# A change to a kernel

A Trainium2 kernel in Tile. Each change is traced through the code before it is run; then its result is given, and at the end why.

## The inputs

From the reference program:

~~~python
D_MODEL = 1024
BATCH = 1
SEQ = 512
DEPTH = 1
GRID_W = 64
CTX_LEN = 256
H_RET = 4
RET_DK = 128
RET_DV = 128
RET_W = H_RET * RET_DV
H_GDN = 4
GDN_DK = 128
GDN_DV = 128
GDN_W = H_GDN * GDN_DV
SHORT_CONV = 3
CHUNK = 128
ROPE_BASE = 10000.0
N_STATE = 2 * RET_W + 2 * GDN_W + 4 * H_GDN
N_QUERY = 2 * RET_W + 2 * GDN_W + 2 * D_MODEL
N_IN = N_STATE + N_QUERY
N_EXPERTS = 64
TOP_K = 8
N_GROUPS = 8
TOPK_GROUPS = 4
D_EXPERT = 256
D_SHARED = 256
ROUTED_SCALE = 2.5
EXPERT_BLOCK = 128
EPS = 1e-6
D_MIX = D_MODEL
CONV_CH = D_MIX // 2
CONV_WIDTH = 31
N_HEADS = 8
HEAD_DIM = (D_MIX - CONV_CH) // N_HEADS
ATTN_W = N_HEADS * HEAD_DIM
NA_ROWS = 8
NA_COLS = 16
QB_W = 16
KB_W = 32
N_EXPERTS_2 = 16
D_EXPERT_2 = 2048
EC_FACTOR = 2
N_MOD = 6
NEG_INF = -1e30
W_IN_COLS = 2 * CONV_CH + 3 * ATTN_W
_drawn_inputs = setup_inputs
def setup_inputs(seed=0):
    out = dict(first_inputs(seed))
    for name, value in second_inputs(seed + 1).items():
        if name != "x":
            out[name + "_2"] = value
    return out
def setup_inputs(seed=0):
    import zlib
    import numpy as np
    out = dict(_drawn_inputs(seed))
    spreads = {}
    factors = {'norm_mix_post': 3.65,
     'norm_ffn_post': 5.486,
     'ret_gn_w': 4.362,
     'gdn_norm_w': 4.1,
     'ctx_2': 3.268,
     'b_mod_2': 4.5,
     'norm_mix_g_2': 8.0,
     'conv_b_2': 8.0,
     'conv_ln_g_2': 8.0,
     'conv_ln_b_2': 8.0,
     'rpb_2': 8.0,
     'norm_ffn_g_2': 8.0}
    for name, (base, spread) in spreads.items():
        noise = np.random.default_rng([zlib.crc32(name.encode()), seed]).standard_normal(out[name].shape)
        drawn = base * np.exp(spread * noise) if base else spread * noise
        out[name] = jnp.asarray(drawn.astype(out[name].dtype))
    for name, factor in factors.items():
        out[name] = (out[name] * factor).astype(out[name].dtype)
    return out
~~~

## The kernel

This version passes the check below. Parts that the changes do not touch are left out, as marked.

~~~python
import itertools
from contextlib import ExitStack
from types import SimpleNamespace
import numpy as np
import concourse.bass as bass
import concourse.tile as tile
from concourse import mybir
from concourse._compat import with_exitstack
F32 = mybir.dt.float32
F32R = mybir.dt.float32r
BF = mybir.dt.bfloat16
I32 = mybir.dt.int32
U32 = mybir.dt.uint32
AF = mybir.ActivationFunctionType
OP = mybir.AluOpType
AX = mybir.AxisListType
PSUM = bass.MemoryType.PSUM
DRAM = bass.MemoryType.DRAM
P = 128
D = 1024
ND = 8
NX = 512
NC_ = 256
# ... lines 24 to 27 left out
NE, FE, CAP, XB = 64, 256, 128, 96
FIRST = 4
FALLING = ((1, 192), (3, 128), (4, 104), (4, 96), (4, 88), (4, 80), (4, 76), (8, 72), (8, 64), (8, 56), (8, 48), (4, 40))
ROOM = [CAP] * FIRST + [c for n, c in FALLING for _ in range(n)]
BLOCKS = [(r, lo, min(c - lo, CAP)) for r, c in enumerate(ROOM) for lo in range(0, c, CAP)]
C_ID, C_UI, C_LI, C_US, C_LS, C_ONE, C_IOTA = range(7)
N_SQ = 7
O_POS = N_SQ * 128
O_NM = O_POS + 8
O_LS8 = O_NM + 4 * 32
O_TOK = O_LS8 + 64
O_ROOM = O_TOK + 4
O_END = O_ROOM + 64
O_COS, O_SIN, O_DF, O_DB = 0, 4 * 64, 4 * 64 + 4 * 128, 4 * 64 + 5 * 128
def make_consts():
    p = np.arange(128)[:, None]
    f = np.arange(128)[None, :]
    sq = np.zeros((N_SQ, 128, 128), np.float32)
    sq[C_ID] = p == f
    sq[C_UI] = p <= f
    sq[C_LI] = p >= f
    sq[C_US] = p < f
    sq[C_LS] = p > f
    sq[C_ONE] = 1.0
    sq[C_IOTA] = f + 0 * p
    tok = np.arange(NX)
    inv = (10000.0 ** (-np.arange(32, dtype=np.float32) / np.float32(32))).astype(np.float32)
    ang = np.concatenate([(tok // 64).astype(np.float32)[:, None] * inv,
                          (tok % 64).astype(np.float32)[:, None] * inv], axis=-1)
    cos = np.cos(ang).astype(np.float32).reshape(4, 128, 64).transpose(1, 0, 2).reshape(128, 256)
    sin = np.sin(ang).astype(np.float32)
    sin = np.concatenate([-sin, sin], axis=-1).reshape(4, 128, 128).transpose(1, 0, 2).reshape(128, 512)
    i = np.arange(128, dtype=np.float32)
    pos = np.zeros((128, 8), np.float32)
    pos[:, 0] = 127 - i
    pos[:, 1] = i
    pos[:, 2] = i + 1
    pos[:, 3] = 128 - i
    pos[:, 4] = 128.0
    pos[:, 5] = i
    pos[:, 6] = [NE - e + (FIRST - e) * 2 ** 17 if e < FIRST else NE - e for e in range(128)]
    room = np.broadcast_to(np.array(ROOM, np.float32), (128, NE))
    nm = np.zeros((128, 4, 32), np.float32)
    for n in range(4):
        b0 = min(max(16 * n - 8, 0), 32)
        for q in range(128):
            gp, r, c8 = q // 64, (q // 8) % 8, q % 8
            qc = 16 * n + 8 * gp + c8
            c0 = min(max(qc - 8, 0), 48)
            for w in range(32):
                kc = b0 + w
                nm[q, n, w] = 0.0 if c0 <= kc < c0 + 16 else -1e30
    ls8 = np.broadcast_to(np.tril(np.ones((8, 8), np.float32), -1).reshape(1, 64), (128, 64))
    tok = i[:, None] + 128.0 * np.arange(4, dtype=np.float32)[None]
    kept = np.concatenate([sq.transpose(1, 0, 2).reshape(128, N_SQ * 128), pos, nm.reshape(128, 128), ls8, tok, room], axis=1)
    first = np.concatenate([cos, sin, np.maximum(f - p, 0), np.maximum(p - f, 0)], axis=1)
    return kept.astype(np.float32), first.astype(np.float32)
R_C, R_CC, R_GMIX, R_GFFN, R_CONV, R_RGN, R_GGN = 0, 8, 16, 24, 32, 68, 72
R_C2, R_CC2, R_GMIX2, R_GFFN2, R_CB2, R_LNG, R_LNB = 76, 84, 92, 100, 108, 112, 116
NE2, FE2, CAP2 = 16, 2048, 64
BIG = float(1 << 20)
NW = 4
# ... lines 90 to 95 stand in the diff
        self.nc = tc.nc
        self.cp = ctx.enter_context(tc.tile_pool(name="cp", bufs=1))
        self.wp = ctx.enter_context(tc.tile_pool(name="wp", bufs=NW))
        self.up = ctx.enter_context(tc.tile_pool(name="up", bufs=1))
        self.pp = ctx.enter_context(tc.tile_pool(name="pp", bufs=8, space=PSUM))
        self.dp = ctx.enter_context(tc.tile_pool(name="dp", bufs=1, space=DRAM))
        self.uid = 0
        self.chains = []
    def nm(self, s):
        self.uid += 1
        return f"{s}_{self.uid}"
    @staticmethod
    def shaped(v, shape):
        if len(shape) == 2:
            return v.rearrange("p (a b) -> p a b", a=shape[0])
        if len(shape) == 3:
            return v.rearrange("p (a b c) -> p a b c", a=shape[0], b=shape[1])
        if len(shape) == 4:
            return v.rearrange("p (a b c d) -> p a b c d", a=shape[0], b=shape[1], c=shape[2])
        return v
    def ps(self, *shape):
        t = self.pp.tile([P, 512], F32, tag="b", name=self.nm("ps"))
        if not shape:
            return t
        return self.shaped(t[:, :int(np.prod(shape))], shape)
    def u(self, *shape, dt=F32, parts=P, name="u"):
        n = int(np.prod(shape))
        words = (n + 1) // 2 if dt == BF else n
        for tag, size, bufs in CLASSES:
            if words <= size:
                break
        else:
            raise ValueError(shape)
        t = self.up.tile([P, size * (2 if dt == BF else 1)], dt, tag=tag, bufs=bufs, name=self.nm(name))
        return self.shaped(t[:parts, :n], shape)
    def wload(self, src):
        t = self.wp.tile([P, 2048], F32, tag="w", name=self.nm("w"))
        n = int(np.prod(src.shape[1:]))
        v = self.shaped(t[:, :n], tuple(src.shape[1:]))
        self.nc.sync.dma_start(v, src)
        return v
    def wrows(self, name, r0, n):
        return self.wload(self.a[name][r0:r0 + n * P].rearrange("(k p) f -> p k f", p=P))
    def wcols(self, name, c0, n):
        return self.wload(self.a[name][:, c0:c0 + n].rearrange("(k p) f -> p k f", p=P))
    def dump(self, name, ap, *idx):
        if name in self.dbg:
            d = self.dbg[name]
            self.nc.sync.dma_start(d[idx] if idx else d, ap)
    def rsqrt(self, x, n, name="rs"):
        nc = self.nc
        y, si, t = self.u(n, name=name), self.u(n, dt=I32, name="rqi"), self.u(n, name="rqu")
        nc.vector.tensor_scalar(si, x.bitcast(I32), 1, None, op0=OP.logical_shift_right)
        nc.vector.tensor_scalar(y.bitcast(I32), si, -1.0, float(0x5F3759DF), op0=OP.mult, op1=OP.add)
        nc.vector.tensor_mul(t, y, y)
        nc.vector.scalar_tensor_tensor(t, t, -0.5, x, op0=OP.mult, op1=OP.mult)
        nc.vector.scalar_tensor_tensor(y, t, 1.5, y, op0=OP.add, op1=OP.mult)
# ... lines 153 to 168 left out
    def acc_mm(self, ps, pairs):
        n = len(pairs)
        for i, (l, r) in enumerate(pairs):
            self.nc.tensor.matmul(ps, l, r, start=(i == 0), stop=(i == n - 1))
    def transposes(self, ps, srcs, parts=P):
        for i, s in enumerate(srcs):
            self.nc.tensor.transpose(ps[:, i], s, self.ident[:parts, :parts])
    def start(self, *gens):
        self.chains += gens
# ... lines 178 to 184 left out
    def dense(self, ps, pairs, every=2):
# ... lines 186 to 197 left out
    def setup(self):
# ... lines 199 to 206 left out
        self.pos = self.cst[:, O_POS:O_NM]
# ... lines 208 to 229 left out
        brow, ps = self.u(512, name="brow"), self.ps()
# ... lines 231 to 274 left out
    def normed_T(self, tiles, A, B, name, perm=False):
        return self.feat_T(self.normed(tiles), A, B, name, perm)
    def normed(self, tiles):
# ... lines 278 to 280 left out
        for t, x in enumerate(tiles):
            y = self.u(D, name="xs")
            nc.vector.tensor_scalar(y, x, rs[:, t:t + 1], None, op0=OP.mult)
            xs.append(y)
# ... lines 285 to 297 left out
    def feat_T(self, xs, A, B, name, perm=False):
# ... lines 299 to 301 left out
        for k in range(ND):
# ... lines 303 to 311 left out
            views.append(big[:, k % per])
# ... lines 313 to 327 left out
        for i, _ in enumerate(self.mod_part("w_mod", 0, cm, mcol, 0, 3)):
# ... lines 329 to 374 left out
        tiles = [(2048, "a")]
# ... lines 376 to 390 left out
    def w_split(self, n, wait):
        for _ in range(wait):
            yield
        if n < len(self.w_groups) and n not in self.w_ready:
# ... lines 395 to 397 left out
            for h in (range(2) if j == 2 else (0,)):
                src = w[:, 4 * h:4 * h + 4] if j == 2 else w[:, :, j * P:(j + 1) * P]
                res.append(self.split(src, (4, 256) if j == 2 else (ND, P), self.nc.gpsimd, "ws"))
# ... lines 401 to 404 left out
        for _ in self.w_split(n, 0):
# ... lines 406 to 411 left out
        ps = self.ps()[:, :n]
# ... lines 413 to 415 left out
        ps = self.ps()[:, :n]
        self.dense(ps, self.three([(w[0][:, k], w[1][:, k]) for k in range(ND)], x), 6 if n == NX else 12)
        return ps
    def gates_ab(self):
        nc = self.nc
        w = self.w_next()[0]
        sb = self.u(NT, parts=16, name="abT")
# ... lines 423 to 434 left out
        be, la, g, gl, eg, egl, et, neg = [new(n) for n in ("be", "la", "g", "gl", "eg", "egl", "et", "neg")]
# ... lines 436 to 438 left out
        nc.vector.tensor_scalar(be, be, 1.0, None, op0=OP.add)
# ... lines 440 to 468 left out
    def gdn_feats(self, g):
# ... lines 470 to 474 left out
        for j in range(2):
            w = self.w_next()[0]
            px, pc = self.feat3(w, self.hx, NX), self.feat3(w, self.hc, NC_)
            self.start(self.gdn_k(g, j, px, pc))
        g.Vx, g.Vc = self.u(2, 4, P, name="gV"), self.u(2, 2, P, name="gV")
        g.Vt = lambda h, n: g.Vx[:, h, n] if n < 4 else g.Vc[:, h, n - 4]
        for j in range(2):
            w = self.w_next()[0]
            px, pc = self.feat3(w, self.hx, NX), self.feat3(w, self.hc, NC_)
            self.start(self.gdn_v(g, j, px, pc))
        for j in range(2):
            self.start(self.gdn_q(g, j, self.feat3(self.w_next()[0], self.hx, NX)))
    def conv_silu(self, parts, ct):
# ... lines 488 to 490 left out
        for ps, n in parts:
# ... lines 492 to 495 left out
            ts.append(t)
        yield
        ths = []
        for t, (_, n) in zip(ts, parts):
            th = self.u(n, name="cvh")
            nc.scalar.activation(th, t, AF.Tanh, scale=0.5)
            ths.append(th)
# ... lines 503 to 508 left out
    def to_rows(self, ts, dsts, scale=1.0):
        pts = []
        for t, d in zip(ts, dsts):
# ... lines 512 to 514 left out
            pts.append(pt)
# ... lines 516 to 518 left out
    def unit_rows(self, dsts, scale):
# ... lines 520 to 522 left out
        for d in dsts:
            cols.append(c)
# ... lines 525 to 539 left out
    def to_cols(self, srcs, dsts):
        pts = []
        for s in srcs:
            pt = self.ps(s.shape[1], P)
            self.transposes(pt, [s[:, i] for i in range(s.shape[1])])
            pts.append(pt)
# ... lines 546 to 549 left out
    def gdn_k(self, g, j, px, pc):
        ts = yield from self.conv_silu([(px, NX), (pc, NC_)], 4 + 2 * g.p + j)
# ... lines 552 to 559 left out
    def gdn_v(self, g, j, px, pc):
        ts = yield from self.conv_silu([(px, NX), (pc, NC_)], 8 + 2 * g.p + j)
        yield from self.to_rows(ts, [g.Vx[:, j], g.Vc[:, j]], 0.5)
        g.v += 1
    def gdn_q(self, g, j, px):
        nc = self.nc
        ts = yield from self.conv_silu([(px, NX)], 2 * g.p + j)
# ... lines 567 to 589 left out
    def gdn_decay(self, g, h):
# ... lines 591 to 597 left out
        for ns in groups:
# ... lines 599 to 601 left out
            pks.append(pk)
        yield
        for pk, ns in zip(pks, groups):
            k = self.u(len(ns), P, name="KK")
            nc.scalar.copy(k, pk)
            KK.append(k)
        for dirn, lm_c, rhs_c, gr in ((0, C_LS, C_UI, groups), (1, C_LI, C_US, groups), (1, C_US, C_LI, groups[:1])):
# ... lines 609 to 615 left out
            for ns in gr:
# ... lines 617 to 619 left out
                pss.append(ps)
            yield
            es = []
            for ps, ns in zip(pss, gr):
                e = self.u(len(ns), P, name="E")
                nc.scalar.activation(e, ps, AF.Exp)
                es.append(e)
# ... lines 627 to 638 left out
    def gdn_chain(self, g):
# ... lines 640 to 646 left out
        for h in range(2):
            for n in range(4):
                self.dump("gdn_o", o[:, 4 * h + n], 2 * g.p + h, slice(n * P, n * P + P))
# ... lines 650 to 658 left out
    def gdn_scan(self, g):
# ... lines 660 to 671 left out
        for step in range(6):
# ... lines 673 to 688 left out
            for i, (d, h) in enumerate(ch):
                n = n_(d)
                R = g.Rx[d][:, 4 * h + n] if n < 4 else g.Rc[d][:, 2 * h + n - 4]
# ... lines 692 to 734 left out
    def out_gate(self, g):
        nc = self.nc
        gz = self.u(2, NX, name="gz")
        for j in range(2):
# ... lines 739 to 741 left out
            g.z.append(gz[:, j])
# ... lines 743 to 756 left out
        ps = self.feat3(self.w_next()[0], self.hx, NX)
        t = self.u(NX, name="gsp")
        nc.scalar.activation(t, ps, AF.Tanh, scale=0.5)
        nc.gpsimd.dma_start(self.gsp[2 * dt_ + br], t)
    def gdn_inverse(self, g):
        nc, Lx, Lc = self.nc, g.Lx, g.Lc
        q = lambda i: slice(32 * i, 32 * i + 32)
# ... lines 764 to 773 left out
        for _ in range(3):
# ... lines 775 to 790 left out
        def part(Ls, nI, d, b0, out):
            L = Ls[d]
            bs = slice(b0, b0 + nI)
            R, X = self.u(nI, P, name="R"), self.u(nI, 64, name="X")
            nc.gpsimd.memset(R, 0.0)
            nc.gpsimd.memset(X, 0.0)
# ... lines 797 to 799 left out
            if d == 0:
                nc.gpsimd.tensor_copy(X[q(0), :, 0:32], Tc[q(0), bs])
                nc.gpsimd.tensor_copy(X[q(1), :, 32:64], Tc[q(1), bs])
            else:
                nc.gpsimd.tensor_copy(X[q(2), :, 0:32], Uc[q(2), bs])
                nc.gpsimd.tensor_copy(X[q(3), :, 32:64], Uc[q(3), bs])
# ... lines 806 to 829 left out
            if d == 0:
                for m in range(2):
                    neg(R[q(2 * m), :, q(2 * m + 1)], p2[q(2 * m)])
                neg(X[q(1), :, 0:32], p2[q(1)])
            else:
                for m in range(2):
                    neg(R[q(2 * m + 1), :, q(2 * m)], p2[q(2 * m + 1)])
                neg(X[q(2), :, 32:64], p2[q(2)])
            yield
            p3 = self.ps(nI, 64)
            for i in range(nI):
                rhs = X[0:64, i] if d == 0 else R[0:64, i, 0:64]
# ... lines 842 to 848 left out
            for i in range(nI):
# ... lines 850 to 852 left out
                else:
                    nc.tensor.matmul(p4[64:128, i], X[64:128, i], Pd[64:128, i], start=True, stop=True,
# ... lines 855 to 861 left out
        parts = [part(Ls, nI, d, b0 + nI * d, out) for Ls, nI, b0, out in ((Lc, 4, 16, g.Rc), (Lx, 8, 0, g.Rx))
                 for d in range(2)]
        live = []
        while parts or live:
            if parts:
                live.append(parts.pop(0))
            live = [x for x in live if next(x, self) is not self]
            yield
    def ret_consts(self):
# ... lines 871 to 888 left out
        for d in range(2):
            s = slice(4 * d, 4 * d + 4)
            for i, pc in enumerate((d, 2 + d, 4)):
                nc.scalar.activation(self.rw[:, i, s], self.lg[:, s], AF.Exp, scale=self.pos[:, pc:pc + 1])
# ... lines 893 to 902 left out
    def ret_feats(self, r):
# ... lines 904 to 909 left out
        for what, ts in (("k", 6), ("v", 6), ("q", 4)):
            w = self.w_next()
            for t in range(ts):
                x, o = (self.hx, t) if t < 4 else (self.hc, t - 4)
                ps = self.ps()[:, :256]
                o = slice(o * P, o * P + P)
                self.dense(ps, self.three([[v[:, o] for v in x[k]] for k in range(ND)],
                                          [[v[:, k % 4] for v in w[k // 4]] for k in range(ND)]), 12)
                if what == "v" or t >= 4:
                    X, C = (r.Vx, r.Vc) if what == "v" else (r.Kx, r.Kc)
                    nc.scalar.copy(X[:, :, t] if t < 4 else C[:, :, t - 4], ps.rearrange("p (h e) -> p h e", h=2))
                else:
                    self.rope(ps, t, (r.Kx if what == "k" else r.Qx)[:, :, t])
    def ret_chain(self, r):
# ... lines 924 to 929 left out
        for h in range(2):
# ... lines 931 to 936 left out
            for i in range(0, 5, 2):
                ns = [[order[d][j] for j in range(i, min(i + 2, 5))] for d in range(2)]
                vws = []
                for d in range(2):
                    for n in ns[d]:
                        vw = self.u(P, name="vw")
                        nc.vector.tensor_scalar(vw, r.Vt(h, n), self.rw[:, 0, 4 * d + hh:][:, :1], None, op0=OP.mult)
                        vws.append(vw)
# ... lines 945 to 981 left out
            for n in range(4):
                self.dump("ret_o", oh[:, n], hh, slice(n * P, n * P + P))
# ... lines 984 to 993 left out
        for i in range(8):
            nc.vector.tensor_scalar(o[:, i], o[:, i], mv[:, i, 0:1], rs[:, i:i + 1], op0=OP.subtract, op1=OP.mult)
        yield
        yield from self.gated(r, o, 0, 0)
    def mix_out(self):
        nc = self.nc
        mT, parts = [self.u(2, NX, name="mT") for _ in range(4)], []
        raw = [[self.wrows(n, 256 * i, 2) for i in range(2)] for n in ("w_gdn_out", "w_ret_out")]
        for br in (1, 0):
# ... lines 1003 to 1011 left out
            for dt_ in range(8):
# ... lines 1013 to 1018 left out
                else:
# ... lines 1020 to 1024 left out
                    if dt_ % 2:
                        hi, lo = self.split(mT[dt_ // 2], (2, NX), name="mp")
                        parts += [(hi[:, j], lo[:, j]) for j in range(2)]
        return parts
    def mix_rows(self):
        nc, mcol = self.nc, self.mcol
        gb = self.load_bcast("norm_mix_post")
        G = self.bcast_row(mcol[:, 16:24, 0], "G1")
        self.tick()
        nc.gpsimd.tensor_scalar(gb, gb, 0.5, None, op0=OP.mult)
        nc.gpsimd.tensor_mul(G, G, gb)
        A = self.mod_cols(self.col[:, R_GFFN:R_GFFN + 8], mcol, 4, 0, "f1")
        rows = [G]
        for cols, n in ((A, "Ar"), (mcol[:, 24:32, 0], "Br")):
            rows.append(self.bcast_row(cols, n))
            self.tick()
        return rows
    def square_split(self, raw, hf, wait):
        if hf == 0:
            self.wsq = [[], []]
        for w in raw:
            for _ in range(wait):
                yield
            hi, lo = self.split(w[:, :, hf * 512:hf * 512 + 512], (2, 512), self.nc.gpsimd, "wq")
            self.wsq[hf] += [(hi[:, j], lo[:, j]) for j in range(2)]
    def square_mm(self, x, raw, step):
        for hf in range(2):
            while len(self.wsq[hf]) < ND:
                self.tick()
            if hf == 0:
                self.start(self.square_split(raw, 1, 2))
            for t in range(4):
                ps = self.ps()
                self.dense(ps, self.three([[v[:, t * P:(t + 1) * P] for v in x[k]] for k in range(ND)], self.wsq[hf]), 6)
                step(t, hf, ps)
    def phase_b(self):
        nc, a, cp, mcol, mT = self.nc, self.a, self.cp, self.mcol, self.mT
        self.h2d = self.dp.tile([NX, D], F32, name="h2d")
        self.acc = self.dp.tile([NX, D], F32, name="acc")
        self.x1 = [self.u(D, name="xr") for _ in range(4)]
        for t in range(4):
            nc.scalar.dma_start(self.x1[t], a["x"][t * P:(t + 1) * P])
        G, Ar, Br = self.rows1
        self.route_setup()
        hT, mixed = [None] * 4, [[self.u(2, name="ss")] for _ in range(4)]
        def step(t, hf, ps):
            m = self.u(512, name="mx")
            nc.scalar.activation(self.u(512, name="junk2"), ps, AF.Square, scale=0.5, accum_out=mixed[t][0][:, hf:hf + 1])
            nc.vector.tensor_mul(m, ps, G[:, hf * 512:hf * 512 + 512])
            mixed[t].append(m)
            if hf:
                hT[t] = self.u(ND, P, name="h2T")
                self.start(self.to_experts(t, mixed[t], Ar, Br, hT[t]))
        self.square_mm(mT, self.wo, step)
        self.xg = [self.u(D, name="xg") for _ in range(4)]
        for t in self.xg:
            nc.gpsimd.memset(t, 0.0)
        wsh = self.wcols("w_sh_gate", 0, 256), self.wcols("w_sh_up", 0, 256), self.wrows("w_sh_down", 0, 2)
        raw = {e: self.expert_loads(e, e) for e in range(EARLY)}
        st = {}
# ... lines 1085 to 1096 stand in the diff
                self.slots(FIRST if b < FIRST else b + 4)
            while nxt < min(n, b + 4) and nxt in self.table:
                st[nxt] = self.ex_gather(nxt)
                nxt += 1
            while nl < min(n, b + 1 + AHEAD):
                r, lo, _ = BLOCKS[nl]
                if lo == 0:
                    raw[r] = self.expert_loads(r if r < FIRST else self.expert_at(nl - FIRST), r)
                nl += 1
            if b == 0:
                ws[0] = self.expert_split(raw.pop(0))
            if b < n:
                cur = ws[BLOCKS[b][0]]
                st[b]["wd"] = cur[2]
                if b + 1 < n and BLOCKS[b + 1][1] == 0:
                    r = BLOCKS[b + 1][0]
                    ws[r] = self.expert_split(raw.pop(r))
                self.ex_gu(st[b], cur[0], 0)
            if b > 0:
                self.ex_hT(st[b - 1])
            if b < n:
                self.ex_gu(st[b], cur[1], 1)
            if b + 1 < n:
                self.ex_T(st[b + 1])
# ... lines 1121 to 1126 stand in the diff
                gb = self.load_bcast("norm_ffn_post")
                G = self.bcast_row(mcol[:, 40:48, 0], "G2")
                nc.gpsimd.tensor_mul(G, G, gb)
        wkv = [self.wcols("w_in_2", 1536 + 256 * i, 256) for i in range(2)]
        self.overflow()
        wkv += [self.wcols("w_in_2", 1536 + 256 * i, 256) for i in (2, 3)]
        ys = [self.u(D, name="moe") for _ in range(4)]
        for t in range(4):
            nc.sync.dma_start(ys[t], self.acc[t * P:(t + 1) * P])
            self.dump("moe1", ys[t], slice(t * P, t * P + P))
        self.x2 = self.x1
        self.hp = []
        self.start(self.to_mixer(ys, G))
        self.kv_done = False
        self.w_stream("w_in_2", [(c + 256 * i + P * j, "a") for i in range(2) for j in range(2) for c in (512, 0)] +
                      [(c + 256 * i, m) for i in range(2) for c, m in ((1024, "c"), (1536, "c"), (2048, "r"))], 3)
        for i in range(3):
            self.w_fetch(i)
        self.ctx2_kv(wkv)
        for n in range(2):
            for _ in self.w_split(n, 0):
                pass
        self.kv_done = True
        self.drain()
    def to_mixer(self, ys, G):
        nc, mcol = self.nc, self.mcol2
        st = []
        for p in range(2):
            ss = self.u(2, name="ss")
            for i in range(2):
                nc.scalar.activation(self.u(D, name="junk"), ys[2 * p + i], AF.Square, accum_out=ss[:, i:i + 1])
            st.append(ss)
        for p in range(2):
            nc.vector.tensor_scalar(st[p], st[p], 1.0 / D, EPS, op0=OP.mult, op1=OP.add)
            rs, ss = self.rsqrt(st[p], 2), self.u(2, name="ss")
            for i in range(2):
                y, x = ys[2 * p + i], self.x2[2 * p + i]
                nc.vector.scalar_tensor_tensor(y, y, rs[:, i:i + 1], G, op0=OP.mult, op1=OP.mult)
                (nc.vector if i else nc.gpsimd).tensor_add(x, x, y)
                self.dump("x2", x, slice((2 * p + i) * P, (2 * p + i) * P + P))
                nc.scalar.activation(self.u(D, name="junk"), x, AF.Square, accum_out=ss[:, i:i + 1])
            st[p] = ss
            yield
        for p in range(2):
            nc.vector.tensor_scalar(st[p], st[p], 1.0 / D, EPS, op0=OP.mult, op1=OP.add)
            rs = self.rsqrt(st[p], 2)
            for i in range(2):
                t = 2 * p + i
                if i:
                    nc.scalar.activation(ys[t], self.x2[t], AF.Copy, scale=rs[:, i:i + 1])
                else:
                    nc.vector.tensor_scalar(ys[t], self.x2[t], rs[:, i:i + 1], None, op0=OP.mult)
            yield
        while not self.kv_done:
            yield
        B, self.hp = mcol[:, 0:8, 0], []
        for k in range(ND):
# ... lines 1184 to 1192 left out
            self.hp.append((hi[:, k % 2], lo[:, k % 2]))
    def to_experts(self, t, mixed, Ar, Br, hT):
# ... lines 1195 to 1201 left out
        for hf in range(2):
            h = slice(hf * 512, hf * 512 + 512)
# ... lines 1204 to 1213 left out
        self.dump("h2", mix, slice(t * P, t * P + P))
# ... lines 1215 to 1225 left out
        ps = self.ps()
        lg = ps[:, :NE]
        self.acc_mm(lg, [(hT[:, k], self.wr[:, k]) for k in range(ND)])
        yield
        yield from self.route(t, lg)
    def rows_T(self, tiles, bigs, name, wait):
# ... lines 1232 to 1241 left out
        for _ in range(wait):
            yield
        for k in range(ND):
            if k % per == 0:
                bigs.append(self.u(per, n * P, name=name))
# ... lines 1247 to 1250 left out
    def route_setup(self):
# ... lines 1252 to 1262 left out
        nc.vector.tensor_copy(self.sconst[:, :, 0], self.pos[:, 5:6].to_broadcast([P, 4]))
# ... lines 1264 to 1269 left out
        self.room = self.u(NE, parts=NE, name="room")
        nc.scalar.dma_start(self.room, a["consts"][:NE, O_ROOM:])
        self.ready = self.routed = 0
        self.sorted, self.table = False, {}
    def route(self, t, lg):
# ... lines 1275 to 1296 left out
        nc.vector.tensor_reduce(keep, gt, axis=AX.X, op=OP.add)
        nc.vector.tensor_scalar(keep, keep, 4.0, None, op0=OP.is_lt)
# ... lines 1299 to 1305 left out
        nc.vector.tensor_scalar(self.selb[:, t], sel, -2e30, None, op0=OP.is_lt)
        nc.vector.tensor_scalar(sel, sel, -2e30, None, op0=OP.is_lt)
        yield
        pp = self.ps()
        self.acc_mm(pp[:, :NE], [(self.mk[:, 1], self.selb[:, i]) for i in range(t)] + [(self.mk[:, 0], self.selb[:, t])])
        wts, ws = self.wts[:, t], self.u(1, name="ws")
        nc.vector.tensor_mul(wts, sc, sel)
        nc.vector.tensor_reduce(ws, wts, axis=AX.X, op=OP.add)
# ... lines 1314 to 1328 left out
    def slot_mm(self, ps, G, aux):
        self.acc_mm(ps[:, 0:3], [(G[:, t], self.sconst[:, t]) for t in range(4)])
        self.acc_mm(ps[:, 3:6], [(G[:, t], aux[:, t]) for t in range(4)])
# ... lines 1332 to 1343 left out
        for _ in self.slots_steps(b0):
            pass
    def slots_steps(self, b0):
# ... lines 1347 to 1350 left out
        ps = self.shaped(bank[:, :6 * n], (n, 6))
        for i in range(n):
            G.append(self.u(4, P, dt=BF, name="G"))
# ... lines 1354 to 1388 left out
    def expert_loads(self, e, r):
        a, e = self.a, slice(e, e + 1) if isinstance(e, int) else bass.ds(e, 1)
# ... lines 1391 to 1395 left out
    def ex_gather(self, b, table=None):
# ... lines 1397 to 1399 left out
        self.nc.gpsimd.indirect_dma_start(out=xg, out_offset=None, in_=self.h2d,
                                          in_offset=bass.IndirectOffsetOnAxis(ap=idx, axis=0),
# ... lines 1402 to 1405 left out
        for raw, eng in zip(w, lo):
            hi, low = self.split(raw, (4, FE), eng, name="we")
            out += [(hi[:, k], low[:, k]) for k in range(4)]
        return out
    def ex_T(self, s):
        nc, c = self.nc, s["c"]
        s["xT"] = []
        for h in range(2):
            pt = self.ps(4, c)
            self.transposes(pt, [s["xg"][:, (4 * h + k) * P:(4 * h + k + 1) * P] for k in range(4)], c)
            hi, lo = self.split(pt, (4, c), name="xT")
            s["xT"] += [(hi[:, k], lo[:, k]) for k in range(4)]
    def ex_gu(self, s, w, i):
        nc, c = self.nc, s["c"]
        if i == 0:
            s["ps"] = self.ps(2, FE)[:c]
        self.dense(s["ps"][:, i], self.three(s["xT"], w), ND)
        if i == 1:
            h = s["h"] = self.u(FE, name="eh")[:c]
            nc.scalar.activation(h, s["ps"][:, 0], AF.Silu)
            nc.vector.tensor_mul(h, h, s["ps"][:, 1])
    def ex_hT(self, s):
        nc, c = self.nc, s["c"]
        pt = self.ps(2, c)
        self.transposes(pt, [s["h"][:, k * P:(k + 1) * P] for k in range(2)], c)
        s["hT"] = self.u(2, c, name="ehT")
        nc.vector.tensor_copy(s["hT"], pt)
    def ex_down(self, s):
        nc, c = self.nc, s["c"]
        y = self.u(D, name="ey")[:c]
        for hf in range(2):
            ps = self.ps()[:c]
            self.acc_mm(ps, [(s["hT"][:, k], s["wd"][k][:, hf * 512:(hf + 1) * 512]) for k in range(2)])
            if hf == 0:
                nc.scalar.activation(y[:, 0:512], ps, AF.Copy, scale=s["sw"])
            else:
                nc.vector.tensor_scalar(y[:, 512:], ps, s["sw"], None, op0=OP.mult)
        nc.gpsimd.indirect_dma_start(out=self.acc, out_offset=bass.IndirectOffsetOnAxis(ap=s["idx"], axis=0),
                                     in_=y, in_offset=None, bounds_check=NX - 1, oob_is_err=False, compute_op=OP.add)
    def shared(self, hT, wg, wu, wd):
        nc = self.nc
        hs = self.u(2, NX, name="hsh")
        for t in range(4):
            for _ in range(16):
                if self.ready <= t:
                    self.tick()
            for j in range(2):
                ps = self.ps(2, P)
                for i, w in enumerate((wg, wu)):
                    self.dense(ps[:, i], [(w[:, k, j * P:(j + 1) * P], hT[t][:, k]) for k in range(ND)], 8)
                h = hs[:, j, t * P:(t + 1) * P]
                nc.scalar.activation(h, ps[:, 0], AF.Silu)
                nc.vector.tensor_mul(h, h, ps[:, 1])
        for t in range(4):
            y = self.u(D, name="ysh")
            for hf in range(2):
                ps = self.ps()
# ... lines 1463 to 1470 stand in the diff
        key, place = self.u(1, parts=NE, name="okey"), self.u(1, parts=NE, name="oplace")
        keys, R = self.u(NE, parts=NE, name="okeys"), self.u(FIRST + NE, parts=NE, name="orank")
        nc.gpsimd.memset(R, 0.0)
        nc.scalar.copy(self.cnt, pc[:NE, 0:1])
        nc.vector.scalar_tensor_tensor(key, pc[:NE, 0:1], float(2 * NE), self.pos[:NE, 6:7], op0=OP.mult, op1=OP.add)
        nc.vector.tensor_copy(keys, pc[:NE, NE:2 * NE])
        yield
        pT, wT = self.u(NX, parts=NE, name="pmT"), self.u(NX, parts=NE, name="wT")
        kr = self.ps()
        nc.tensor.transpose(kr[:NE, 0:NE], self.pos[:NE, 6:7].to_broadcast([NE, NE]), self.ident[:NE, :NE])
        nc.vector.scalar_tensor_tensor(keys, keys, float(2 * NE), kr[:NE, 0:NE], op0=OP.mult, op1=OP.add)
        nc.vector.tensor_scalar(keys, keys, key, None, op0=OP.is_gt)
        nc.vector.tensor_reduce(place, keys, axis=AX.X, op=OP.add)
        nc.vector.tensor_scalar(R[:, 1:NE + 1], self.sq(C_IOTA)[:NE, 0:NE], place, None, op0=OP.is_equal)
        room = self.u(1, parts=NE, name="oroom")
        nc.vector.tensor_mul(keys, R[:, 1:NE + 1], self.room)
        nc.vector.tensor_reduce(room, keys, axis=AX.X, op=OP.add)
        nc.vector.tensor_copy(R[:, FIRST:FIRST + 1], R[:, FIRST + 1:FIRST + 2])
        for src, dst in ((self.pm, pT), (self.wts, wT)):
            pt = self.ps()
            for t in range(4):
                nc.tensor.transpose(pt[:NE, t * P:(t + 1) * P], src[:, t], self.ident)
            nc.scalar.copy(dst, pt[:NE])
            yield
        nb = len(BLOCKS) - FIRST
        Rs = R[:, FIRST:NE + 1]
        four = self.u(NE // 4, parts=NE, name="four")
        Rp = R[:, FIRST:].rearrange("p (g i) -> p g i", i=4)
        nc.vector.scalar_tensor_tensor(four, Rp[:, :, 3], float(NE), Rp[:, :, 2], op0=OP.mult, op1=OP.add)
        for i in (1, 0):
            nc.vector.scalar_tensor_tensor(four, four, float(NE), Rp[:, :, i], op0=OP.mult, op1=OP.add)
        nc.tensor.matmul(kr[0:1, NE:NE + NE // 4], self.pos[:NE, 5:6], four, start=True, stop=True)
        self.order = self.u(NE // 4, parts=1, dt=I32, name="order")
        nc.vector.tensor_copy(self.order, kr[0:1, NE:NE + NE // 4])
        ps = self.ps(2, 4, nb)
        for i, src in enumerate((pT, wT)):
            for t in range(4):
                nc.tensor.matmul(ps[:, i, t], src[:, t * P:(t + 1) * P], Rs, start=True, stop=True)
        self.pms, self.auxs = self.u(4, nb, name="pms"), self.u(4, nb, 3, dt=BF, name="auxs")
        w = self.u(4, nb, name="wsr")
        nc.scalar.copy(self.pms, ps[:, 0])
        nc.vector.tensor_copy(w, ps[:, 1])
# ... lines 1513 to 1520 stand in the diff
        for b in range(4):
            nc.vector.tensor_tensor(ge[:, b:b + 1], self.cnt, los[:, b:b + 1], op=OP.is_gt)
        nc.vector.tensor_reduce(ex, ge, axis=AX.X, op=OP.add)
        yield
        pe = self.ps()
        nc.tensor.matmul(pe[:NE, 0:1], self.sq(C_US)[:NE, :NE], ex, start=True, stop=True)
        nc.tensor.matmul(pe[0:1, 1:2], ex, self.ones[:NE, 0:1], start=True, stop=True)
        yield
        nc.vector.tensor_copy(exb, pe[:NE, 0:1])
        self.nX = self.cp.tile([1, 1], I32, name="nX")
# ... lines 1531 to 1563 stand in the diff
        nc.scalar.dma_start(self.xkd.rearrange("x p t -> p x t"), xk)
        nc.scalar.dma_start(self.xed.rearrange("x o -> o x"), ei)
    def over_slots(self, k8):
        nc = self.nc
        aux, r = self.u(4, 1, 3, dt=BF, name="oaux"), self.u(4, 1, name="ores")
        self.w_parts(aux, k8[:, 4:8].rearrange("p (t o) -> p t o", o=1), r)
        G = self.u(4, P, dt=BF, name="G")
        nc.vector.tensor_tensor(G, self.iota4, k8[:, 0:4, None].to_broadcast([P, 4, P]), op=OP.is_equal)
        ps = self.ps(1, 6)
        self.slot_mm(ps[:, 0], G, aux[:, :, 0])
        return self.slot_cols(ps, 1)
    def overflow(self):
        nc, tc = self.nc, self.tc
        n = nc.values_load(self.nX, min_val=0, max_val=XB)
        with tc.For_i(0, n, 1) as x:
            k8 = self.u(8, name="k8")
            nc.sync.dma_start(k8, self.xkd[bass.ds(x, 1)].rearrange("o p t -> p (o t)"))
            cell = self.u(1, dt=I32, parts=1, name="cell")
            nc.sync.dma_start(cell, self.xed[bass.ds(x, 1)])
            wg, wu, wd = self.expert_split(self.expert_loads(nc.sync.value_load(cell, min_val=0, max_val=NE - 1), 0))
            idx, sw = self.over_slots(k8)
            s = self.ex_gather(0, (idx, sw))
            s["wd"] = wd
            self.ex_T(s)
            self.ex_gu(s, wg, 0)
            self.ex_gu(s, wu, 1)
            self.ex_hT(s)
            self.ex_down(s)
    def ctx2_rows(self):
        nc, a, cp = self.nc, self.a, self.cp
        ct = [self.u(D, name="ct2") for _ in range(2)]
        for t in range(2):
            nc.scalar.dma_start(ct[t], a["ctx_2"][t * P:(t + 1) * P])
        gm, mcol = self.col[:, R_GMIX2:R_GMIX2 + 8], self.mcol2
        self.A2x = self.mod_cols(gm, mcol, 1, 0, "x2")
        Ac = self.mod_cols(gm, mcol, 1, 1, "c2")
        crow = self.u(P, name="crow")
        nc.scalar.dma_start(crow, a["conv_rows"])
        yield
        xs = self.normed(ct)
        yield
        self.hc2 = self.feat_T(xs, Ac, mcol[:, 0:8, 1], "hc2")
        yield
        self.cw = cp.tile([P, P], F32, name="cw")
        pt = self.ps(1, P)
        self.transposes(pt, [crow])
        nc.scalar.copy(self.cw, pt[:, 0])
    def ctx2_kv(self, w):
        nc, hc = self.nc, self.hc2
        self.kc = self.u(4, NC_, name="kc")
        self.vc = self.u(2, 512, name="vc")
        for i in range(2):
            for j in range(2):
                ps = self.feat(w[i], j, hc, NC_)
                nc.scalar.copy(self.kc[:, 2 * i + j], ps)
        for i in range(2):
            for t in range(2):
# ... lines 1621 to 1630 left out
    def conv_mixer(self, h):
# ... lines 1632 to 1634 left out
        for i in range(2):
            vs = []
            for j in range(2):
# ... lines 1638 to 1643 left out
                vs.append(v)
            ys.append(self.u(2, NX, name="cy"))
            taps.append(self.conv_taps(i, vs, ys[i]))
# ... lines 1647 to 1650 left out
    def conv_taps(self, i, vs, y):
        nc = self.nc
        for k in range(31):
            for j in range(2):
                tap = self.cw[:, 4 * k + 2 * i + j:][:, :1]
                if k == 0:
                    nc.vector.tensor_scalar(y[:, j], vs[j][:, 0:NX], tap, None, op0=OP.mult)
                else:
                    nc.vector.scalar_tensor_tensor(y[:, j], vs[j][:, k:k + NX], tap, y[:, j], op0=OP.mult, op1=OP.add)
            yield
    def conv_tail(self, ys):
# ... lines 1662 to 1684 left out
        for t in range(4):
            x = yt[t // 2][:, t % 2]
            nc.vector.tensor_scalar(x, x, mv[:, t, 0:1], rs[:, t:t + 1], op0=OP.subtract, op1=OP.mult)
            yield
        self.yc = []
        for ct in range(4):
# ... lines 1691 to 1704 left out
            self.yc.append([v[:, ct % 2] for v in yc])
            yield
    def attn_proj(self, h, taps):
# ... lines 1708 to 1713 left out
        def half(i):
# ... lines 1715 to 1720 left out
            for t in range(4):
                ps, o = self.ps()[:, :256], slice(t * P, t * P + P)
# ... lines 1723 to 1725 left out
            c = slice(256 * i, 256 * i + 256)
# ... lines 1727 to 1729 left out
        for _ in half(0):
            next(taps, None)
        for _ in taps:
            pass
        return (qT, kT, ((Vt[0], Vt[1]), (Vb[0], Vb[1]), (Vb[1], Vb[2]), (Vt[2], Vt[3]))), half(1)
    def attention(self, qkv, dense, fill):
# ... lines 1736 to 1740 left out
        st, bts, pos, sums = {}, {}, {}, {}
# ... lines 1742 to 1753 left out
        def scores(u):
# ... lines 1755 to 1762 left out
            nc.vector.tensor_reduce(mx, ps, axis=AX.X, op=OP.max, negate=True)
# ... lines 1764 to 1770 left out
        def turn(u):
            pt = self.ps(4, P)
            self.transposes(pt, [st[u]["e"][:, c * P:(c + 1) * P] for c in range(4)])
            pT = st[u]["pT"] = self.u(4, P, name="apT")
            nc.scalar.copy(pT, pt)
        def values(u):
            hd, n = units[u]
            if n == 0:
                pos[hd] = self.ps(4, 64)
            vs = [x[:, 64 * hd:64 * hd + 64] for x in vloc[n]] + [self.vc[:, c, 64 * hd:64 * hd + 64] for c in range(2)]
            self.acc_mm(pos[hd][:, n], [(st[u]["pT"][:, c], vs[c]) for c in range(4)])
            del st[u]
            if n == 3:
                sm = sums.pop(hd)
                nc.vector.reciprocal(sm, sm)
                for t in range(2):
                    nc.vector.tensor_mul(ot[t][:, :, 64 * hd:64 * hd + 64], pos[hd][:, 2 * t:2 * t + 2],
                                         sm[:, 2 * t:2 * t + 2, None].to_broadcast([P, 2, 64]))
        def gather(pr):
# ... lines 1790 to 1797 left out
            self.ya.append([v[:, pr % 2] for v in ya])
# ... lines 1799 to 1827 left out
        for _ in fill:
            pass
    def phase_d(self):
# ... lines 1831 to 1835 left out
        for i in range(4):
            self.dump("yconv", y[i][0].bitcast(F32), slice(i * P, i * P + P))
            self.dump("yattn", y[4 + i][0].bitcast(F32), slice(i * P, i * P + P))
# ... lines 1839 to 1842 left out
        aff = self.u(NX, parts=NE2, name="aff")
# ... lines 1844 to 1848 left out
        self.acc_mm(shift, [(mcol[:, 24 + k:25 + k, 0].to_broadcast([P, P]), wr[:, k]) for k in range(ND)])
# ... lines 1850 to 1854 left out
        def step(t, hf, ps):
            hh, m = slice(hf * 512, hf * 512 + 512), self.u(512, name="mx")
# ... lines 1857 to 1874 left out
        dst, ps = self.u(512, name=name), self.ps(4, P)
# ... lines 1876 to 1883 left out
    def afford(self, t, hf, ss, Ar, Br, hs, w, lsh, xT, aff):
# ... lines 1885 to 1897 left out
        ps = self.ps()
        self.acc_mm(ps[:, :NE2], [(xT[:, k], w[:, k]) for k in range(ND)])
# ... lines 1900 to 1902 left out
        nc.vector.tensor_reduce(mx, lg, axis=AX.X, op=OP.max, negate=True)
# ... lines 1904 to 1913 left out
        self.dump("h4", h, slice(t * P, t * P + P))
    def rank2(self, cur):
        nc, cp = self.nc, self.cp
        v = self.u(CAP2, parts=NE2, name="tval")
        for r in range(8):
            s = slice(8 * r, 8 * r + 8)
            nc.vector.max(v[:, s], cur)
            nx = self.u(NX, parts=NE2, name="affr")
# ... lines 1922 to 1926 left out
        nc.vector.tensor_scalar(selb, pt, -1e29, None, op0=OP.is_lt)
        nc.vector.tensor_scalar(sel, pt, -1e29, None, op0=OP.is_lt)
        pp = self.ps(4, NE2)
        for t in range(4):
            self.acc_mm(pp[:, t], [(self.mk2[:, 1], selb[:, i]) for i in range(t)] + [(self.mk2[:, 0], selb[:, t])])
# ... lines 1932 to 1934 left out
    def expert2_in(self, e, hs):
# ... lines 1936 to 1940 left out
        px = self.ps()
        for t in range(4):
            for j in range(2):
                nc.tensor.matmul(px[64 * j:64 * j + 64], Gt[:, t], hs[t][:, 512 * j:512 * j + 512],
                                 start=(t == 0), stop=(t == 3), tile_position=(0, 64 * j))
        xg, xT = self.u(4, P, name="xg2"), self.u(2, 4, CAP2, name="xT2")
        nc.vector.tensor_copy(xg.rearrange("p a b -> p (a b)"), px)
# ... lines 1948 to 1995 left out
        py = self.ps()
# ... lines 1997 to 2040 left out
def layout(inputs):
# ... lines 2042 to 2048 left out
    d["b_rows"] = np.concatenate([f("b_mod")[0].reshape(48, 128), f("b_mod_2")[0].reshape(48, 128),
                                  np.zeros((32, 128), np.float32)], axis=0)
# ... lines 2051 to 2055 left out
    rows = np.concatenate([v.reshape(-1, 128) for v in r], axis=0)
    d["rows"] = np.concatenate([rows, np.zeros((128 - rows.shape[0], 128), np.float32)], axis=0)
    d["heads"] = np.concatenate([f("ret_log_decay").ravel(), f("gdn_a_log").ravel(), f("gdn_dt_bias").ravel()])
    cw = f("conv_w_2")[0].reshape(124, 128)
    d["conv_rows"] = np.concatenate([cw, np.zeros((4, 128), np.float32)], axis=0)
# ... lines 2061 to 2078 left out
~~~

## The check

Each version is built for the chip and then run in the instruction-level simulator with its race detector on. The run must end, and the outputs must be finite and agree with the reference within bounds. A version can fail by a data race, a semaphore race, a deadlock, NaN or inf, wrong values, a read of memory that it has not written, or a refusal by the build. The simulator fills memory that was never written with NaN and refuses most reads of bytes that still belong to an earlier tile. Tile gives a tile its slot at its first write; tiles of one tag take their slots in the order in which the code first writes them, while other ready work may be reordered; a deadlock over slots is found when the kernel is built. The race detector takes semaphore waits and drains, with what follows from them, as order. Queue order serves between TensorE's matmuls and transposes, except in the row-tile case below; on another engine it does not order a compute instruction's write after an earlier compute instruction's read, whatever the distance. It also counts as data races, when nothing orders them, two engines on one PSUM bank and 32-partition quadrant, reads included; two matmuls from different row tiles of one tiling mode into one bank and quadrant; and two Pool instructions in which different Q7 cores both read or both write the same 16 partitions, the cores being counted from each operand's start partition. A wait on an engine's compute instruction covers its earlier compute instructions. Most reads of SBUF or PSUM bytes last written under another tensor's name are refused, padding included.

## Change 1, to the kernel above

~~~diff
--- before.py
+++ after.py
@@ -90,6 +90,10 @@
 AHEAD, EARLY = 1, 2
 TAPS = 16
 CLASSES = (("z", 64, 12), ("s", 128, 24), ("u1", 256, 8), ("u2", 512, 12), ("u4", 1024, 30))
+def slowly(steps, n):
+    for _ in steps:
+        for _ in range(n):
+            yield
 class K:
     def __init__(self, ctx, tc, a, out, dbg, stop):
         self.ctx, self.tc, self.a, self.out, self.dbg, self.stop = ctx, tc, a, out, dbg or {}, stop
@@ -1085,12 +1089,11 @@
         self.start(self.first(st))
         self.shared(hT, *wsh)
         self.drain()
-        self.plan = self.over_plan()
         n, nxt, nl, ws = len(BLOCKS), 2, EARLY, {}
         for b in range(n + 1):
             if b == 0:
                 self.ex_T(st[0])
-                self.start(self.plan)
+                self.start(self.sort_plan())
             while b + 2 == FIRST and not self.sorted:
                 self.tick()
             if b + 2 == FIRST or b >= FIRST and b % 4 == 0 and b + 4 < n:
@@ -1121,6 +1124,8 @@
             if b > 0:
                 self.ex_down(st.pop(b - 1))
             self.tick()
+            if b == 8:
+                self.start(slowly(self.over_plan(), 4))
             if b == n - 13:
                 self.start(self.ctx2_rows())
             if b == n - 5:
@@ -1463,8 +1468,8 @@
                 self.dense(ps, [(hs[:, k, t * P:(t + 1) * P], wd[:, k, hf * 512:(hf + 1) * 512]) for k in range(2)], 2)
                 nc.scalar.copy(y[:, hf * 512:(hf + 1) * 512], ps)
             nc.scalar.dma_start(self.acc[t * P:(t + 1) * P], y)
-    def over_plan(self):
-        nc, a = self.nc, self.a
+    def sort_plan(self):
+        nc = self.nc
         pc = self.ps()
         self.acc_mm(pc[:NE, 0:1], [(self.selb[:, t], self.mk[:, 1, 0:1]) for t in range(4)])
         self.acc_mm(pc[:NE, NE:2 * NE], [(self.mk[:, 1, :NE], self.selb[:, t]) for t in range(4)])
@@ -1513,8 +1518,10 @@
         nc.vector.tensor_scalar(self.pms[:, :, 1], self.pms[:, :, 1], -float(CAP), None, op0=OP.add)
         yield
         self.w_parts(self.auxs, w, self.u(4, nb, name="wres"))
-        self.sorted = True
-        yield
+        self.sorted, self.own = True, (room, pT, wT)
+    def over_plan(self):
+        nc, a = self.nc, self.a
+        room, pT, wT = self.own
         ge, ex, exb, los = [self.u(n, parts=NE, name="ovc") for n in (4, 1, 1, 5)]
         for b in range(5):
             nc.vector.tensor_scalar(los[:, b:b + 1], room, float(CAP * b), None, op0=OP.add)
@@ -1531,33 +1538,34 @@
         nc.vector.tensor_copy(self.nX, pe[0:1, 1:2])
         iox = self.sq(C_IOTA)[:NE, 0:XB]
         M = self.u(4, XB, parts=NE, name="ovM")
-        vs = []
         for b in range(4):
             t = self.u(1, parts=NE, name="ovt")
             nc.vector.tensor_scalar(t, exb, float(b), None, op0=OP.add)
             nc.vector.tensor_scalar(M[:, b], iox, t, ge[:, b:b + 1], op0=OP.is_equal, op1=OP.mult)
-            m, m2 = self.u(NX, parts=NE, name="ovm"), self.u(NX, parts=NE, name="ovm2")
-            nc.vector.tensor_scalar(m, pT, los[:, b:b + 1], None, op0=OP.is_ge)
-            nc.vector.tensor_scalar(m2, pT, los[:, b + 1:b + 2], None, op0=OP.is_lt)
-            nc.vector.tensor_mul(m, m, m2)
-            nc.vector.tensor_scalar(m2, pT, los[:, b:b + 1], 1.0, op0=OP.subtract, op1=OP.add)
-            nc.vector.tensor_mul(m2, m2, m)
-            nc.vector.tensor_mul(m, m, wT)
-            vs.append((m2, m))
-            yield
-        px, pw = self.ps(4, XB), self.ps(4, XB)
+        yield
+        xk = self.u(XB, 8, name="xk")
         for t in range(4):
-            self.acc_mm(px[:, t], [(vs[b][0][:, t * P:(t + 1) * P], M[:, b]) for b in range(4)])
-            self.acc_mm(pw[:, t], [(vs[b][1][:, t * P:(t + 1) * P], M[:, b]) for b in range(4)])
-        yield
-        xk = self.u(XB, 8, name="xk")
-        nc.vector.tensor_scalar(xk[:, :, 0:4].rearrange("p x t -> p t x"), px, -1.0, None, op0=OP.add)
-        nc.vector.tensor_copy(xk[:, :, 4:8].rearrange("p x t -> p t x"), pw)
-        nc.tensor.matmul(pe[0:1, 32:32 + 4 * XB], self.pos[:NE, 5:6], M.rearrange("p b x -> p (b x)"), start=True, stop=True)
-        yield
+            px = self.ps(2, XB)
+            tok, vs = slice(t * P, (t + 1) * P), []
+            for b in range(4):
+                m, m2 = self.u(P, parts=NE, name="ovm"), self.u(P, parts=NE, name="ovm2")
+                nc.vector.tensor_scalar(m, pT[:, tok], los[:, b:b + 1], None, op0=OP.is_ge)
+                nc.vector.tensor_scalar(m2, pT[:, tok], los[:, b + 1:b + 2], None, op0=OP.is_lt)
+                nc.vector.tensor_mul(m, m, m2)
+                nc.vector.tensor_scalar(m2, pT[:, tok], los[:, b:b + 1], 1.0, op0=OP.subtract, op1=OP.add)
+                nc.vector.tensor_mul(m2, m2, m)
+                nc.vector.tensor_mul(m, m, wT[:, tok])
+                vs.append((m2, m))
+            for i in range(2):
+                self.acc_mm(px[:, i], [(vs[b][i], M[:, b]) for b in range(4)])
+            nc.vector.tensor_scalar(xk[:, :, t], px[:, 0], -1.0, None, op0=OP.add)
+            nc.vector.tensor_copy(xk[:, :, 4 + t], px[:, 1])
+            yield
+        pe = self.ps(4, XB)
+        nc.tensor.matmul(pe[0:1].rearrange("p b x -> p (b x)"), self.pos[:NE, 5:6], M.rearrange("p b x -> p (b x)"),
+                         start=True, stop=True)
         ef, ei = self.u(XB, parts=1, name="eidf"), self.u(XB, dt=I32, parts=1, name="eid")
-        pe4 = pe[0:1, 32:32 + 4 * XB].rearrange("p (b x) -> p x b", b=4)
-        nc.vector.tensor_reduce(ef, pe4, axis=AX.X, op=OP.add)
+        nc.vector.tensor_reduce(ef, pe[0:1].rearrange("p b x -> p x b"), axis=AX.X, op=OP.add)
         nc.vector.tensor_copy(ei, ef)
         self.xkd = self.dp.tile([XB, P, 8], F32, name="xkd")
         self.xed = self.dp.tile([XB, 1], I32, name="eidd")
~~~

### Trace

1. The diff, hunk by hunk.
- Hunk 1: adds `slowly(steps, n)`, a pacing generator. No buffers.
- Hunk 2: drops `self.plan`; starts `sort_plan()` at `b == 0`.
- Hunk 3: starts `slowly(self.over_plan(), 4)` at `b == 8`.
- Hunk 4: renames the first half `sort_plan`.
- Hunk 5: `sort_plan` ends by setting `self.sorted` and `self.own = (room, pT, wT)`; one `yield` goes. `room` (tag z), `pT`, `wT` (tag u2) now live longer.
- Hunk 6: masks `m`, `m2` go from 512 words (u2) to 128 (s). `px` is one bank of tag b per `t`, shape (2, 96). `xk` (u4) is filled per `t`. The expert-id matmul gets a new bank `pe`.

2. Constants. FALLING counts add to 1+3+4·5+8·4+4 = 60, so ROOM has 64 entries. The 192 entry splits into two blocks: n = 65, nb = 61. So `n - 13` = 52 and `n - 5` = 60. `BLOCKS[4]` = (4, 0, 128), `BLOCKS[5]` = (4, 128, 64), `BLOCKS[8]` = (7, 0, 128).

3. Is `self.own` set before `over_plan` reads it? At b = 2, `while b + 2 == FIRST and not self.sorted: self.tick()` spins until the last line of `sort_plan` has run, and that line sets both names. The generator body first runs after b = 8. Closed by that `while`.

4. Does `over_plan` finish before `overflow()` reads `self.nX`, `self.xkd`, `self.xed`? Yields: after `ex`, after the two `pe` matmuls, after `M`, and four in the `t` loop: 7. `slowly` turns them into 28 yields, and the tail runs on tick 29. Each trip has one printed `self.tick()`, so the tail is traced by b = 37, well before 65. The body of `tick` is left out; the loop of step 3 uses it as advancing each chain.

5. How long does a tick take? `ex_gu` calls `self.dense(..., self.three(s["xT"], w), ND)`. `s["xT"]` has 8 entries; three products each gives about 24 matmuls with `every` = 8. `dense` and `three` are left out. If `dense` ticks, a trip has about 5 to 7 ticks and a `slowly` step lasts under one trip; if not, four trips. Both cases are carried below.

6. PSUM banks (tag b, 8 slots). The first `pe` is written after yield 1 and last read by `tensor_copy(self.nX, pe[0:1, 1:2])` after yield 2, so it lives for 4 ticks. Before the change it lived to the end, beside `px` and `pw`. Main-loop banks per trip: `ex_gu` 1, `ex_hT` 1, `ex_T` 2, `ex_down` 2, `slots` 1 on some trips. Their readers are traced next to them, except `s["ps"]`, which lasts from `ex_gu(...,0)` to `ex_gu(...,1)`. A slot comes at first write from the free pool, so one held bank leaves 7 for at most about 2 to 3 concurrent ones. No cycle forms from this count.

7. Flags in the new `px = self.ps(2, XB)`. 192 fp32 columns, one bank. `acc_mm` writes `px[:, 0]` with four matmuls, `start` on the first, then `px[:, 1]` likewise. Does the second `start` spoil the first group? The Trainium skill, "PSUM — Partial Sum Buffer", states that the start flag clears the written-bits of the bank and not its data, and it warns against two groups open together. Group 0 is complete before group 1 starts, since "TensorE: Matmul & The Clock Gate" in the Trainium skill states that matmuls start and end in program order. Both readers are on VectorE and traced after both groups, so only one reading engine touches the bank.

8. Operands of those matmuls. lhsT `vs[b][i]` is [64, 128] on partitions 0–63; rhs `M[:, b]` is [64, 96]; output [128, 96]. Both operands start at partition 0, one row tile. All 64×128 of `m`, `m2` are written by `tensor_scalar` before use. `vs[b]` = (m2, m), so i = 0 gives position+1 and i = 1 weight, the roles of old `px` and `pw`.

9. `xk` layout. For t = 0: `xk[:, :, 0]` = position − 1 offset and `xk[:, :, 4]`; for t = 3: columns 3 and 7. All 8 columns over 96 rows and 128 partitions are written before the DMA to `xkd`. `over_slots` reads `k8[:, 0:4]` as positions and `k8[:, 4:8]` as weights, which matches. The output has a stride of 8 fp32, one PSUM input each: legal on VectorE. `pT[:, tok]` selects the same tokens as old `vs[b][0][:, t*P:(t+1)*P]`.

10. New `pe = self.ps(4, XB)`. 384 columns, at most 512. lhsT `pos[:NE, 5:6]` [64, 1], rhs [64, 384], `start=True`. The reduce reads exactly `pe[0:1]`, viewed p x b, all written by that matmul. `M` is fully written in the b loop.

11. Tag s, 24 slots. Each t allocates 8 tiles in one step, all read by matmuls traced in the same step, so the peak is 8 extra and transient. Those matmuls need a PSUM slot, available by step 6. What else sits in s? `self.u(2, c)` for c ≤ 64 and printed short-lived tiles; 64-word `self.room` falls to z. The `xT` halves depend on `split`, left out. At b = 8 to about 30, c is 128 down to 72, so `ehT` (144–256 words) is in u1. The printed lines show nothing near 16 other live s tiles.

12. Tag u2, 12 slots. Old peak from the plan: `pT`, `wT` and 8 masks = 10 at once. New: `pT`, `wT` (2) from about b = 1 until the t = 3 step, plus `M` (384 words, u2): 3. Is 9 enough for the expert loop? It needs `xT` hi/lo for two halves and two blocks (up to 8 if fp32 in u2), `we` splits (1024 words, u4, or u2 if bf16) and `G`. The sizes depend on `split`, left out. The passing version held `pT` and `wT` through the same kind of trips with more beside them.

13. Tag z, 12 slots. Now held from `sort_plan` to `over_plan`: `room`, besides `self.order` and `self.sconst`. During `over_plan`: `ge`, `ex`, `exb`, `los`; `room` dies after `los`, `ex` after the matmuls, `ge`, `exb` after `M`; `los` lasts to t = 3. The four `ovt` are each read at once. Peak from the plan is about 4, overlapping `slots` at b = 8, 12, 16, whose tables are left out. The full sum cannot be formed.

14. Tag u4, 30 slots: `xk` (768 words) holds one slot over 16 ticks, against one step before. One slot more.

15. Ordering. No semaphore is written by hand; `pT`, `wT`, `room` remain live tiles until their last traced read, so their bytes are still theirs. No new Pool instruction appears. `self.cnt` and `nX` are unchanged.

16. Weighing. Values, flags and coverage hold on the printed lines. The open risk is a slot deadlock at build in z, u2 or s, whose totals rest on omitted lines; printed peaks fall for u2 and PSUM. The riskiest new access is the late read of `pT`, `wT`, `room`, closed by `self.sorted, self.own = True, (room, pT, wT)` with the wait at b = 2. The version is expected to pass.

Verdict before the run: it passes the check (chance of passing: 70 in 100).

### Result

The version passed the check.

## Why change 1 passed

A near version deadlocked:

~~~text
DeadlockException: Deadlock detected!
Tile xTh_1902_9151 (needed by I-9153, InstTensorCopy from kernel.py::166) is waiting for a slot of tag 'u2' of pool 'up' (bufs=12); all of that tag's slots are held by auxs_1582_7635, ovM_1859_8938, ovm2_1862_8943, ovm2_1867_8991, ovm2_1894_9098, ovm_1861_8942, ovm_1866_8990, ovm_1893_9097, pmT_1572_7578, wT_1573_7579, xTh_1899_9142, xTl_1900_9143.
[cut]
~~~

From that version to this one:

~~~diff
--- before.py
+++ after.py
@@ -1539,31 +1539,32 @@
         iox = self.sq(C_IOTA)[:NE, 0:XB]
         M = self.u(4, XB, parts=NE, name="ovM")
-        vs = []
         for b in range(4):
             t = self.u(1, parts=NE, name="ovt")
             nc.vector.tensor_scalar(t, exb, float(b), None, op0=OP.add)
             nc.vector.tensor_scalar(M[:, b], iox, t, ge[:, b:b + 1], op0=OP.is_equal, op1=OP.mult)
-            m, m2 = self.u(NX, parts=NE, name="ovm"), self.u(NX, parts=NE, name="ovm2")
-            nc.vector.tensor_scalar(m, pT, los[:, b:b + 1], None, op0=OP.is_ge)
-            nc.vector.tensor_scalar(m2, pT, los[:, b + 1:b + 2], None, op0=OP.is_lt)
-            nc.vector.tensor_mul(m, m, m2)
-            nc.vector.tensor_scalar(m2, pT, los[:, b:b + 1], 1.0, op0=OP.subtract, op1=OP.add)
-            nc.vector.tensor_mul(m2, m2, m)
-            nc.vector.tensor_mul(m, m, wT)
-            vs.append((m2, m))
-            yield
-        px, pw = self.ps(4, XB), self.ps(4, XB)
+        yield
+        xk = self.u(XB, 8, name="xk")
         for t in range(4):
-            self.acc_mm(px[:, t], [(vs[b][0][:, t * P:(t + 1) * P], M[:, b]) for b in range(4)])
-            self.acc_mm(pw[:, t], [(vs[b][1][:, t * P:(t + 1) * P], M[:, b]) for b in range(4)])
-        yield
-        xk = self.u(XB, 8, name="xk")
-        nc.vector.tensor_scalar(xk[:, :, 0:4].rearrange("p x t -> p t x"), px, -1.0, None, op0=OP.add)
-        nc.vector.tensor_copy(xk[:, :, 4:8].rearrange("p x t -> p t x"), pw)
-        nc.tensor.matmul(pe[0:1, 32:32 + 4 * XB], self.pos[:NE, 5:6], M.rearrange("p b x -> p (b x)"), start=True, stop=True)
-        yield
+            px = self.ps(2, XB)
+            tok, vs = slice(t * P, (t + 1) * P), []
+            for b in range(4):
+                m, m2 = self.u(P, parts=NE, name="ovm"), self.u(P, parts=NE, name="ovm2")
+                nc.vector.tensor_scalar(m, pT[:, tok], los[:, b:b + 1], None, op0=OP.is_ge)
+                nc.vector.tensor_scalar(m2, pT[:, tok], los[:, b + 1:b + 2], None, op0=OP.is_lt)
+                nc.vector.tensor_mul(m, m, m2)
+                nc.vector.tensor_scalar(m2, pT[:, tok], los[:, b:b + 1], 1.0, op0=OP.subtract, op1=OP.add)
+                nc.vector.tensor_mul(m2, m2, m)
+                nc.vector.tensor_mul(m, m, wT[:, tok])
+                vs.append((m2, m))
+            for i in range(2):
+                self.acc_mm(px[:, i], [(vs[b][i], M[:, b]) for b in range(4)])
+            nc.vector.tensor_scalar(xk[:, :, t], px[:, 0], -1.0, None, op0=OP.add)
+            nc.vector.tensor_copy(xk[:, :, 4 + t], px[:, 1])
+            yield
+        pe = self.ps(4, XB)
+        nc.tensor.matmul(pe[0:1].rearrange("p b x -> p (b x)"), self.pos[:NE, 5:6], M.rearrange("p b x -> p (b x)"),
+                         start=True, stop=True)
         ef, ei = self.u(XB, parts=1, name="eidf"), self.u(XB, dt=I32, parts=1, name="eid")
-        pe4 = pe[0:1, 32:32 + 4 * XB].rearrange("p (b x) -> p x b", b=4)
-        nc.vector.tensor_reduce(ef, pe4, axis=AX.X, op=OP.add)
+        nc.vector.tensor_reduce(ef, pe[0:1].rearrange("p b x -> p x b"), axis=AX.X, op=OP.add)
         nc.vector.tensor_copy(ei, ef)
         self.xkd = self.dp.tile([XB, P, 8], F32, name="xkd")
~~~

The tightest place is tag u2, `("u2", 512, 12)`. Starting `slowly(self.over_plan(), 4)` at `b == 8` spreads the plan across expert trips, each needing four `xT` tiles together: both `ex_gu` calls read all of `s["xT"]`.

The near version kept `self.u(NX, parts=NE, name="ovm")`: 512-word masks, one pair per step, last read by matmuls traced after all four pairs. Its message lists `auxs`, `ovM`, `pmT`, `wT`, six masks and two `xT` tiles, 12 slots. The waiting `xTh_1902_9151` precedes the fourth pair in the tag's write order, so the masks cannot be released, and the two `xT` tiles need the waiting one. The build found the cycle, so no program was produced.

The deciding rule is a count from the code and Tile's slot order: tiles held across an `ex_T`, plus four, must fit in 12. `m, m2 = self.u(P, parts=NE, name="ovm"), self.u(P, parts=NE, name="ovm2")` keeps it. At 128 words the masks fall in tag s (24 slots), and their `acc_mm` readers come before the step's `yield`. The plan then holds four u2 tiles, leaving eight.

The passing kernel also had the 512-word masks. It ran the plan unslowed, so likely no `ex_T` fell between the third pair and the matmuls; `tick` and `dense` are left out.

On a chip. No chip run of this version is shown, and a pass in the simulator leaves that open.

The trace in hindsight. The forecast was right. Steps 11 and 12 decided it, seeing the masks leave u2, and step 16 named a slot deadlock in z, u2 or s as the open risk without singling out the u2 count.

Step 12 miscounts. "= 10 at once" omits `M` (384 words) and `auxs` (732 bf16, 366 words): the old peak is 12. "plus `M` (384 words, u2): 3" omits `auxs`: 4 are held. "Is 9 enough" should be 8. It also lists `G` among the loop's u2 needs, but `self.u(4, P, dt=BF, name="G")` is 256 words and falls in u1. It closed on the passing version, not on a count.

Steps 4, 5, 11, 12 and 13 rested on left-out `tick`, `dense`, `split` and `slots`. The build settles the z, s, u2 and PSUM slot doubts, and the near version's message places `xT` in u2.

To carry over. When a traced generator is slowed or moved into a busy loop, list every tile of each tag that stays live across its yields, including tiles left by earlier phases. Add the tiles that the loop needs together, and compare the sum with the tag's `bufs`.
